# A change to a kernel

A Trainium2 kernel in raw Bass. Each change is traced through the code before it is run; then its result is given, and at the end why.

## The inputs

From the reference program:

~~~python
D_MODEL = 1024
BATCH = 1
SEQ = 512
DEPTH = 1
HEAD_DIM = 64
ROPE_DIM = HEAD_DIM // 4
ROPE_THETA = 500000.0
NORM_EPS = 1e-6
D_FF = 2816
NSA_HEADS = 8
NSA_KV_GROUPS = 2
NSA_HPG = NSA_HEADS // NSA_KV_GROUPS
CMP_BLOCK = 32
CMP_STRIDE = 16
CMP_HIDDEN = 2 * HEAD_DIM
SLC_BLOCK = 64
SLC_TOPN = 16
WIN = 512
Q_BLOCK = 128
FORCE = 1e9
DIL_PAIRS = ((128, 1), (512, 4), (2048, 16))
DIL_GROUPS = len(DIL_PAIRS)
DIL_HEADS = 4
DIL_BLOCK = 128
NSA_Q = NSA_HEADS * HEAD_DIM
NSA_KV = NSA_KV_GROUPS * HEAD_DIM
DIL_W = DIL_HEADS * HEAD_DIM
IN_SIZES = (NSA_Q, 6 * NSA_KV, 3 * NSA_HEADS, 3 * DIL_GROUPS * DIL_W, 2 * D_MODEL)
N_IN = sum(IN_SIZES)
NEG = -1e30
kernel_name = "hybrid_nsa_dilated_macaron_block"
_drawn_inputs = setup_inputs
def setup_inputs(seed: int = 0) -> dict:
    key = jax.random.key(seed)
    ks = jax.random.split(key, 20)
    f32 = jnp.float32
    def w(k, shape, fan_in):
        return jax.random.normal(k, shape, f32) * fan_in ** -0.5
    def gain(k, shape):
        return 1.0 + 0.02 * jax.random.normal(k, shape, f32)
    x = jax.random.normal(ks[0], (BATCH, SEQ, D_MODEL), f32)
    offset = jax.random.randint(ks[1], (BATCH, 1), 0, 4096, dtype=jnp.int32)
    positions = (offset + jnp.arange(SEQ, dtype=jnp.int32)[None, :]).astype(jnp.int32)
    return {
        "x": x,
        "positions": positions,
        "norm_ffn1": gain(ks[2], (DEPTH, D_MODEL)),
        "ffn1_w_in": w(ks[3], (DEPTH, D_MODEL, 2 * D_FF), D_MODEL),
        "ffn1_w_out": w(ks[4], (DEPTH, D_FF, D_MODEL), D_FF),
        "norm_mix": gain(ks[5], (DEPTH, D_MODEL)),
        "w_in": w(ks[6], (DEPTH, D_MODEL, N_IN), D_MODEL),
        "cmp_pos": 0.02 * jax.random.normal(ks[7], (DEPTH, 2, CMP_BLOCK, HEAD_DIM), f32),
        "cmp_w1": w(ks[8], (DEPTH, 2, CMP_BLOCK * HEAD_DIM, CMP_HIDDEN), CMP_BLOCK * HEAD_DIM),
        "cmp_w2": w(ks[9], (DEPTH, 2, CMP_HIDDEN, HEAD_DIM), CMP_HIDDEN),
        "w_branch_nsa": w(ks[10], (DEPTH, NSA_Q, D_MODEL), NSA_Q),
        "w_branch_dil": w(ks[11], (DEPTH, DIL_W, D_MODEL), DIL_W),
        "w_out": w(ks[12], (DEPTH, D_MODEL, D_MODEL), D_MODEL),
        "norm_ffn2": gain(ks[13], (DEPTH, D_MODEL)),
        "ffn2_w_in": w(ks[14], (DEPTH, D_MODEL, 2 * D_FF), D_MODEL),
        "ffn2_w_out": w(ks[15], (DEPTH, D_FF, D_MODEL), D_FF),
        "norm_final": gain(ks[16], (D_MODEL,)),
    }
def setup_inputs(seed=0):
    import zlib
    import numpy as np
    out = dict(_drawn_inputs(seed))
    spreads = {}
    factors = {'norm_ffn1': 6.455,
     'norm_mix': 8.0,
     'cmp_pos': 37.616,
     'norm_ffn2': 18.692,
     'norm_final': 8.163}
    for name, (base, spread) in spreads.items():
        noise = np.random.default_rng([zlib.crc32(name.encode()), seed]).standard_normal(out[name].shape)
        drawn = base * np.exp(spread * noise) if base else spread * noise
        out[name] = __import__('jax').numpy.asarray(drawn.astype(out[name].dtype))
    for name, factor in factors.items():
        out[name] = (out[name] * factor).astype(out[name].dtype)
    return out
~~~

## The kernel

This version passes the check below. Parts that the changes do not touch are left out, as marked.

~~~python
from contextlib import ExitStack
import numpy as np
import concourse.bass as bass
from concourse import mybir
ALU = mybir.AluOpType
ACT = mybir.ActivationFunctionType
AX = mybir.AxisListType
F32 = mybir.dt.float32
F32R = mybir.dt.float32r
BF16 = mybir.dt.bfloat16
I32 = mybir.dt.int32
P = 128
T = 512
D = 1024
FF = 2816
TT = T // P
# ... lines 17 to 19 left out
DH = 64
HPG = 4
NCMP = 31
NC = 32
# ... lines 24 to 28 left out
SCALE = DH ** -0.5
# ... lines 30 to 35 left out
CLS = 4
NEAR = 2 * P
# ... lines 38 to 40 left out
BANDCOL = CMPCOL + P
# ... lines 42 to 46 left out
def shape_constants():
# ... lines 48 to 62 left out
    n = np.arange(NC)[None, :]
    for qt in range(TT):
        ok = (n * 16 + 31 <= qt * P + q) & (n < NCMP)
        b[:, CMPCOL + qt * NC:CMPCOL + (qt + 1) * NC] = np.where(ok, 0, -BIG)
# ... lines 67 to 70 left out
def build(nc, x, positions, norm_ffn1, ffn1_w_in, ffn1_w_out, norm_mix, w_in, cmp_pos, cmp_w1, cmp_w2,
# ... lines 72 to 74 left out
    with outer:
        def sem(name):
            return outer.enter_context(nc.semaphore(name))
        def sb(name, shape, dt=F32, scope=outer):
            return scope.enter_context(nc.sbuf_tensor(name, shape, dt))
        xT = sb("xT", [P, KD, T])
# ... lines 81 to 86 left out
        xg_hi = sb("xg_hi", [P, KD, T], F32R)
        xg_lo = sb("xg_lo", [P, KD, T], F32R)
# ... lines 89 to 91 left out
        rstd_row = sb("rstd_row", [P, T])
        cos_t = sb("cos_t", [P, T])
        sin_t = sb("sin_t", [P, T])
        sumsq = sb("sumsq", [P, T])
        square = sb("square", [P, 2, T])
        tmp_a = sb("tmp_a", [P, T])
        tmp_b = sb("tmp_b", [P, T])
# ... lines 99 to 102 left out
        ident = const[:, 0:P]
        ones = const[:, P:2 * P]
        freq = const[:, 2 * P:2 * P + 1]
        with ExitStack() as scope:
            x_nat = sb("x_nat", [P, TT, D], F32, scope)
        with ExitStack() as scope:
            p_hi = sb("p_hi", [P, FT, T], F32R, scope)
            p_lo = sb("p_lo", [P, FT, T], F32R, scope)
        y_scope = ExitStack()
        y = sb("y", [P, 6, T], F32, y_scope)
        with ExitStack() as scope:
            pool = sb("pool", [P, 16, T], F32, scope)
# ... lines 115 to 125 stand in the diff
            hid_t = sb("hid_t", [P, 2, DH], F32, scope)
            v_stage = sb("v_stage", [P, TT, 256], F32, scope)
        with ExitStack() as scope:
            slots = [sb(f"slot_{i}", [P, T], F32R, scope) for i in range(28)]
        y_parts = [(slots[10 + c], slots[i]) for c, i in enumerate((3, 7, 8, 9, 16, 17))]
        merged = [(slots[18 + m], slots[i]) for m, i in enumerate((0, 1, 2, 4, 5, 6, 26, 27))]
# ... lines 132 to 137 stand in the diff
        def ktiles(w):
            return w.rearrange("(k p) c -> p k c", p=P)
        win = ktiles(w_in[0])
        MU = []
        def columns(cols, c):
            MU.append((c * len(cols) * KD, [((i * KD * c, KD, c), win[:, :, at:at + c])
                                            for i, at in enumerate(cols)], True))
# ... lines 145 to 147 left out
        MU.append((KD * VCOL, [((0, KD, VCOL), win[:, :, at:at + c], 0, to)
                               for at, c, to in ((KCOL + 3 * P, P, 0), (KCOL + 5 * P, P, P), (GCOL, NG, 2 * P))], True))
# ... lines 150 to 152 left out
        for u in range(2):
            MU.append((SLOT, [((i * KD * P, KD, P), wq[:, :, g, (2 * u + i) * DH:(2 * u + i + 1) * DH], 0, g * DH)
                              for i in range(2) for g in range(2)], True))
            U_Q.append(len(MU) - 1)
        U_VD = [columns([DCOL + 2 * DW + g * 256, DCOL + 2 * DW + g * 256 + P], P) for g in range(3)]
        def heads_swapped(cols):
            MU.append((SLOT, [((i * KD * P, KD, P), win[:, :, at + (DH - to):at + (DH - to) + DH], 0, to)
                              for i, at in enumerate(cols) for to in (0, DH)], True))
# ... lines 161 to 163 left out
        nsa_w = w_branch_nsa[0].rearrange("(g h d) c -> g d h c", g=2, d=DH)
# ... lines 165 to 171 left out
        for mm in range(KD // 2):
            gate_unit(2 * mm + 2)
            cs = slice(mm * 256, mm * 256 + 256)
            MU.append((6 * 256, [((0, 4, 256), nsa_w[0][:, :, cs], 0), ((0, 4, 256), nsa_w[1][:, :, cs], DH),
                                 ((1024, 2, 256), dil_w[:, :, cs])], True))
            U_BR[mm] = len(MU) - 1
            gate_unit(2 * mm + 3)
        wo = ktiles(w_out[0])
        U_WO = []
        for mm in range(KD // 2):
            cs = slice(mm * 256, mm * 256 + 256)
            MU.append((SLOT, [((h * 1024, 4, 256), wo[:, 4 * h:4 * h + 4, cs]) for h in range(2)], True))
            U_WO.append(len(MU) - 1)
# ... lines 185 to 189 left out
        total = [0, 0]
# ... lines 191 to 243 left out
        cmp_ready = sem("cmp_kv_ready")
        gate_ready = sem("gates_ready")
        scores_psum = sem("scores_in_psum")
        bias_ready = sem("minus_max_ready")
        exp_ready = sem("exp_ready")
        factor_ready = sem("factor_ready")
        scaled_ready = sem("probs_scaled")
        trans_psum = sem("probs_t_in_psum")
        pt_act = sem("probs_t_copied_by_scalar")
        pv_psum = sem("pv_in_psum")
        y_read = sem("y_read")
# ... lines 255 to 262 left out
        m_hi = sem("merged_hi_ready")
        m_lo = sem("merged_lo_ready")
        wo_psum = sem("w_out_in_psum")
        z_ready = sem("final_gained")
        fin_psum = sem("final_in_psum")
        fin_act = sem("final_by_scalar")
# ... lines 269 to 278 stand in the diff
        def spans(qts):
            ends = [0]
            for qt in qts:
                ends.append(ends[-1] + (qt + 1) * P)
            return [(qt, ends[j], (qt + 1) * P) for j, qt in enumerate(qts)]
        def width_of_item(it):
# ... lines 285 to 291 stand in the diff
        KDS = [13, 4]
        CH = [("t", U_CTOK, 0, "tok0"), ("t", U_CTOK, 1, "tok1"), ("t", U_K, 0, "ks"), ("t", U_K, 1, "kw")]
        CH += [("n", U_V, tt, "v") for tt in range(TT)]
        CH += [("t", U_Q[u], i, f"q{2 * u + i}") for u in range(2) for i in range(2)]
        N_CH1 = len(CH)
        CH += [("n", U_VD[g], tt, f"vd{g}") for g in range(3) for tt in range(TT)]
        CH += [("t", U_QK[0][g], i, f"{'qk'[i]}d0{g}") for g in range(3) for i in range(2)]
        N_CH2 = len(CH)
# ... lines 300 to 303 left out
        slot_of |= {f"q{i}": Q_RAW + i for i in range(4)}
        slot_of |= {f"{'qk'[i]}d{hp}{g}": (QD, KDS)[i][hp] + g for i in range(2) for hp in range(2) for g in range(3)}
        roped_slot = {n: (Q_ROPE + int(n[1]) if n[0] == "q" and len(n) == 2 else s)
# ... lines 307 to 317 left out
        def release(j):
# ... lines 319 to 331 left out
            return wo_psum, 2 * U_WO.index(u) + 2
# ... lines 333 to 344 left out
        STEPS += chunks(C_V, C_Q + 1) + [("gates",), ("chunk", C_Q + 1), ("chunk", C_Q + 2), ("hidden",), ("chunk", C_Q + 3),
                                         ("hidden_t",), ("chunk", N_CH1, (0, KD // 2)), ("cmp_kv",),
                                         ("chunk", N_CH1, (KD // 2, KD)), ("read_rest",), ("attend", 0, len(ITEMS))]
        def pieces_of(c):
            k = KD // 2 if CH[c][0] == "n" else KD // 4
            return [(c, at, at + k) for at in range(0, KD, k)]
        PIECES = [piece for c in range(N_PRE, len(CH)) for piece in pieces_of(c)]
        N_QKV = sum(c < N_CH3 for c, _, _ in PIECES)
        QKV_STEPS, LAST_STEP = N_NSA + 2, len(ITEMS) - 2
        FILL, done = {}, 0
        for n in range(-1, len(ITEMS)):
# ... lines 356 to 362 left out
            done += len(took)
        def filled(n):
            c, part = FILL.get(n, (0, (0, 0)))
            return c if part[1] == KD else None
        def fill_of(c):
# ... lines 368 to 374 stand in the diff
                unit = CH[filled(n)][1] + 2
                wanted = min([m for m in FILL if CH[FILL[m][0]][1] == unit], default=n + 3)
                for half in range(2):
                    SPLITS.setdefault(n + 1 + half + (wanted > n + 3), []).append((unit, half))
        def by_class(name):
            return name in ("vd1", "vd2")
        def roped_by_class(name):
            return name[1] == "d" and (name[0] == "q" or name[3] != "0")
        def bank_of(c):
            return 7 if c >= N_PRE else 5 if c == N_CH1 else c % 4
        def wo_bank(m):
            return m % 2 + (4 if m >= 4 else 0)
        def probs_t_of(n):
            if n < N_NSA:
                return probs_t[:, n % 2, :]
            return (probs_t[:, 0, :], probs_t[:, 1, :],
                    v_stage[:, :, :].rearrange("p t c -> p (t c)"))[(n - N_NSA) % 3]
        def wait_probs_t_free(eng, n):
            if n - N_NSA == 2:
                for tt in range(TT):
                    eng.wait_ge(class_landed[tt], 16 * CLS * 2)
            elif n - N_NSA > 2:
                eng.wait_ge(pv_psum, n - 2)
            elif n >= 2:
                eng.wait_ge(pv_psum, n - 1)
        def splits_y(n):
            return n - N_NSA - 9 if 0 <= n - N_NSA - 9 < 5 else None
        def merge_banks(m):
            return ((7, 2), 0) if m % 2 == 0 else ((6, 3), 4)
        def gate_args(m):
            return (tmp_a[:, :], tmp_b[:, :]) if m % 2 == 0 else (square[:, 0, :], square[:, 1, :])
        block = outer.enter_context(nc.Block())
        def load(sp, j, s, pieces):
            for piece in pieces:
                (at, k, c), src = piece[0], piece[1]
                p0 = piece[2] if len(piece) > 2 else 0
                rows = src.shape[0]
                dst = w_raw[p0:p0 + rows, s, at:at + k * c].rearrange("p (k c) -> p k c", k=k)
# ... lines 413 to 415 left out
        def sync_ffn(sp, base, wi, wd, before=None):
# ... lines 417 to 438 left out
        def _(sp):
            xv = x[0].rearrange("(t p) d -> p t d", p=P)
            def x_halves():
                for h in range(2):
                    cols = slice(h * D // 2, (h + 1) * D // 2)
# ... lines 444 to 446 left out
            for u, (_, pieces, _) in enumerate(MU):
# ... lines 448 to 450 left out
                if u == U_Q[0]:
                    sp.wait_ge(proj_read, 2)
                    for kv in range(2):
                        for par in range(2):
                            for g in range(2):
                                sp.dma_start(pool[par * DH:par * DH + DH, 12 + 2 * kv + g, 0:T - par],
                                             pool[g * DH:g * DH + DH, 10 + kv, par:T]).then_inc(tokens_landed, 16)
# ... lines 458 to 464 left out
        def pool_squares(pe, n):
            for m in range(KD if n < 3 else KD - 1):
                v = KD * n + m
                pe.wait_ge(sq_ready, v + 1)
                if m == 0:
                    if n:
                        pe.wait_ge(col_psum, n)
                    nc.gpsimd.tensor_copy(sumsq[:, :], square[:, m % 2, :]).then_inc(acc_done, 1)
                else:
                    pe.wait_ge(acc_done, v)
                    nc.gpsimd.tensor_tensor(sumsq[:, :], sumsq[:, :], square[:, m % 2, :], ALU.add).then_inc(acc_done, 1)
        def pool_rope(pl, c):
# ... lines 477 to 481 left out
            for at in (0, DH):
                for i, j in ((0, 8), (8, 0)):
                    pl.dma_start(tmp_a[at + i:at + i + 8, :], x[at + j:at + j + 8, :]).then_inc(swap_landed, 16)
            nc.gpsimd.tensor_tensor(tmp_b[:, :], x, cos_t[:, :], ALU.mult).then_inc(cos_ready, 1)
            pl.wait_ge(swap_landed, 64 * (r + 1))
            nc.gpsimd.tensor_tensor(tmp_a[:, :], tmp_a[:, :], sin_t[:, :], ALU.mult).then_inc(sin_ready, 1)
# ... lines 488 to 502 left out
        def _(pl):
# ... lines 504 to 507 left out
            pl.dma_start(cos_t[:, :].bitcast(I32), positions.broadcast_to([P, T])).then_inc(pos_landed, 16)
# ... lines 509 to 514 left out
            pl.dma_start(w2[:, :, :], cmp_w2[0].rearrange("v h d -> h v d")).then_inc(small_landed, 16)
            nc.gpsimd.memset(k_cmp[:, :], 0.0)
            nc.gpsimd.memset(probs_t[:, :, :], 0.0).then_inc(padded, 1)
# ... lines 518 to 524 left out
        def act_split(act, j, it=0):
# ... lines 526 to 533 left out
            nc.scalar.activation(w_hi[:, s, 0:w], w_raw[:, s, 0:w], ACT.Copy).then_inc(hi_ready, 1)
# ... lines 535 to 541 left out
        def act_split_first(act, h):
            act.wait_ge((half_landed, landed[0])[h], 32)
            nc.scalar.activation(first_half(w_hi, h), first_half(w_raw, h), ACT.Copy).then_inc((half_hi, hi_ready)[h], 1)
        def act_first_hi(act, m):
            act.wait_ge(xt_psum, m + 1)
            nc.scalar.activation(xg_hi[:, m, :], ps[:, m, :], ACT.Copy, scale=gains[:, 0, m:m + 1]).then_inc(g_hi, 1)
        def act_square(act, m):
# ... lines 549 to 553 left out
            nc.scalar.activation(square[:, m % 2, :], xT[:, m, :] if m < 2 else ps[:, m, :],
                                 ACT.Square).then_inc(sq_ready, 1)
        def act_gain(act, n, m0, it=0):
# ... lines 557 to 560 left out
            if n < 3:
                nc.scalar.activation(tile_of(xg_hi, m), tile_of(xT, m), ACT.Copy,
                                     scale=gains[:, n, bass.ds(m, 1)]).then_inc(g_hi, 1)
            nc.scalar.activation(square[:, m0 % 2, :], tile_of(xT, m), ACT.Square).then_inc(sq_ready, 1)
            if n == 3:
                nc.scalar.activation(tile_of(xT, m), tile_of(xT, m), ACT.Copy,
                                     scale=gains[:, n, bass.ds(m, 1)]).then_inc(z_ready, 1)
# ... lines 568 to 570 left out
        def act_ffn(act, i, base, norm):
            S = ffn_sems[i]
            def evac(f):
# ... lines 574 to 576 left out
                nc.scalar.activation(tile_of(p_hi, f), tmp_b[:, :], ACT.Copy).then_inc(S["prod_hi"], 1)
# ... lines 578 to 586 left out
            for s in range(2):
                act_split(act, base + FT + s)
                evac(FT - 2 + s)
                if i == 0 and s:
                    act.wait_ge(rope_args, 1)
                    nc.scalar.activation(sin_t[:, :], sin_t[:, :], ACT.Sin, scale=0.5).then_inc(rope_sines, 1)
# ... lines 593 to 601 left out
                act_gain(act, norm + 1, KD - 2 + ml)
                if ml == 0:
                    nc.scalar.activation(warm[:, :], ones[:, 0:1], ACT.Sqrt)
        def act_exp(act, n):
            it, e, b = ITEMS[n], n % 2, 2 * (n % 2)
            act.wait_ge(bias_ready, n + 1)
# ... lines 608 to 614 stand in the diff
                         for g in range(2) for j, (_, at, w) in enumerate(spans(it[3]))]
            else:
                nc.scalar.activation(probs[:, e, 0:T].rearrange("p (a k) -> p a k", a=2), ps[:, b:b + 2, 0:NEAR], ACT.Exp,
                                     bias=stat[:, e, 1, 0:1], scale=-1.0,
                                     accum_out=stat[:, e, 2, 0:1]).then_inc(exp_ready, 1)
                return
            for i, at, w, m, total in parts:
                last = nc.scalar.activation(probs[:, e, i * T + at:i * T + at + w], ps[:, b + i, at:at + w], ACT.Exp,
                                            bias=stat[:, e, 1, m:m + 1], scale=-1.0,
                                            accum_out=stat[:, e, 2, total:total + 1])
            last.then_inc(exp_ready, 1)
        def act_copy_probs(act, n):
            it, pt = ITEMS[n], probs_t_of(n)
            act.wait_ge(trans_psum, n + 1)
# ... lines 629 to 635 stand in the diff
            else:
                nc.scalar.activation(pt[:, 0:T], ps[:, 4, :], ACT.Copy).then_inc(pt_act, 1)
        def act_y(act, n):
            act.wait_ge(pv_psum, n + 1)
            src, dst = ps[:, 6, :], y[:, ends_pair(n), :]
            if n >= N_NSA:
                src, dst = src.rearrange("p (r i) -> p r i", r=CLS), dst.rearrange("p (i r) -> p r i", r=CLS)
            nc.scalar.activation(dst, src, ACT.Copy).then_inc(y_read, 1)
# ... lines 644 to 649 left out
        def act_split_y(act, c):
            act.wait_ge(y_read, c + 1)
            act.wait_ge(scores_psum, N_NSA + 8)
            nc.scalar.activation(y_parts[c][0][:, :], y[:, c, :], ACT.Copy).then_inc(y_hi_ready, 1)
# ... lines 654 to 670 left out
        def _(act):
# ... lines 672 to 675 left out
            nc.scalar.activation(warm[:, :], warm[:, :], ACT.Copy)
# ... lines 677 to 709 left out
            for m in range(KD):
# ... lines 711 to 713 left out
                nc.scalar.activation(merged[m][0][:, :], gate_args(m)[0], ACT.Copy).then_inc(m_hi, 1)
# ... lines 715 to 725 left out
            for tt in range(TT):
# ... lines 727 to 730 left out
                nc.scalar.activation(final_view(tt)[:, 0:T], ps[:, 2 * tt, :], ACT.Copy,
                                     scale=rstd_col[:, tt:tt + 1]).then_inc(fin_act, 1)
        chain = [0]
        def link(dve, ins):
            chain[0] += 1
            ins.then_inc(dve_chain, 1)
            dve.wait_ge(dve_chain, chain[0])
        V = nc.vector
        def dve_split(dve, j, it=0, half=None):
# ... lines 740 to 748 left out
        def dve_split_first(dve, h):
            dve.wait_ge((half_hi, hi_ready)[h], 1)
            V.tensor_tensor(first_half(w_lo, h), first_half(w_raw, h), first_half(w_hi, h).bitcast(F32),
                            ALU.subtract).then_inc((half_lo, lo_ready)[h], 1)
        def dve_gain(dve, n, m0, it=0):
            m, v = m0 + it, KD * n + m0 + it
            if n < 3:
                dve.wait_ge(g_hi, v + 1)
                V.scalar_tensor_tensor(out=tile_of(xg_lo, m), in0=tile_of(xT, m), scalar=gains[:, n, bass.ds(m, 1)],
                                       in1=tile_of(xg_hi, m).bitcast(F32), op0=ALU.mult,
                                       op1=ALU.subtract).then_inc(g_lo, 1)
        def dve_rstd(dve, n):
            var, std, inv, t = (norm_s[:, i, :] for i in range(4))
            dve.wait_ge(col_psum, n + 1)
            V.tensor_scalar(var, ps[:, 7, 0:2 * TT].rearrange("p (t two) -> p t two", two=2)[:, :, 0],
                            1.0 / D, EPS, ALU.mult, ALU.add).then_inc(var_ready, 1)
# ... lines 765 to 769 left out
            if n == 3:
                V.tensor_tensor(rstd_col[:, :], inv, t, ALU.mult).then_inc(row_ready, 1)
# ... lines 772 to 780 left out
        def dve_ffn(dve, i, base, norm):
            S = ffn_sems[i]
            def evac(f, s):
                dve.wait_ge(S["unit_done"], f + 1)
                V.tensor_tensor(tmp_a[:, :], ps[:, 2 * s, :], rstd_row[:, :], ALU.mult).then_inc(S["gate_scaled"], 1)
                if not (isinstance(f, int) and f == 0):
                    dve.wait_ge(S["prod_lo"], f)
                V.tensor_tensor(tmp_b[:, :], ps[:, 2 * s + 1, :], rstd_row[:, :], ALU.mult).then_inc(S["value_scaled"], 1)
                dve.wait_ge(S["silu_ready"], f + 1)
                dve.wait_ge(S["value_scaled"], f + 1)
                V.tensor_tensor(tmp_b[:, :], tmp_a[:, :], tmp_b[:, :], ALU.mult).then_inc(S["prod_ready"], 1)
                dve.wait_ge(S["prod_hi"], f + 1)
                V.tensor_tensor(tile_of(p_lo, f), tmp_b[:, :], tile_of(p_hi, f).bitcast(F32),
                                ALU.subtract).then_inc(S["prod_lo"], 1)
            def residual(m0, it=0):
                v = KD * (norm + 1) + m0 + it
                dve.wait_ge(S["unit_done"], FT + 2 * (m0 + it + 1))
                V.scalar_tensor_tensor(out=tile_of(xT, m0 + it), in0=ps[:, 4 + m0 % 2, :], scalar=0.5,
                                       in1=tile_of(xT, m0 + it), op0=ALU.mult, op1=ALU.add).then_inc(x_new, 1)
# ... lines 800 to 826 left out
        def dve_rope_tables(dve, part):
# ... lines 828 to 832 left out
            elif part == 1:
                turns = tmp_a[:, :]
                link(dve, V.tensor_scalar(turns, angle, float(1 / (2 * np.pi)), MAGIC, ALU.mult, ALU.add))
                link(dve, V.tensor_scalar(turns, turns, MAGIC, None, ALU.subtract))
                for piece in TWO_PI:
                    link(dve, V.scalar_tensor_tensor(out=angle, in0=turns, scalar=-piece, in1=angle,
                                                     op0=ALU.mult, op1=ALU.add))
                link(dve, V.scalar_tensor_tensor(out=turns, in0=angle, scalar=-1.0, in1=angle,
                                                 op0=ALU.mult, op1=ALU.max))
                V.tensor_scalar(cos_t[:, :], turns, -0.5, float(np.pi / 2), ALU.mult, ALU.add).then_inc(rope_args, 1)
                dve.wait_ge(rope_args, 1)
            else:
                dve.wait_ge(rope_sines, 2)
                link(dve, V.scalar_tensor_tensor(out=tmp_a[:, :], in0=sin_t[:, :], scalar=2.0, in1=cos_t[:, :],
                                                 op0=ALU.mult, op1=ALU.mult))
                link(dve, V.tensor_tensor(cos_t[:, :], sin_t[:, :], sin_t[:, :], ALU.mult))
                link(dve, V.tensor_scalar(cos_t[:, :], cos_t[:, :], -2.0, 1.0, ALU.mult, ALU.add))
                link(dve, V.tensor_copy(sin_t[:, :], tmp_a[:, :]))
        def dve_chunk(dve, c):
# ... lines 852 to 854 left out
            if kind == "n":
# ... lines 856 to 860 left out
                if name == "v":
                    V.tensor_scalar(gates[:, i, :], ps[:, b, 256:VCOL], rstd_col[:, i:i + 1], None, ALU.mult)
                V.tensor_scalar(dst, ps[:, b, 0:256], rstd_col[:, i:i + 1], None, ALU.mult).then_inc(proj_read, 1)
            elif name in ("gm0", "gm1", "gm2", "gm3"):
# ... lines 865 to 867 left out
                V.tensor_tensor(gate_args(m)[i], ps[:, b, :], rstd_row[:, :], ALU.mult).then_inc(proj_read, 1)
            else:
                V.tensor_tensor(pool[:, slot_of[name], :], ps[:, b, :], rstd_row[:, :], ALU.mult).then_inc(proj_read, 1)
        def dve_tokens(dve):
            dve.wait_ge(tokens_landed, 16 * 8)
            dve.wait_ge(padded, 1)
            for kv in range(2):
                for g in range(2):
                    tv = pool[:, 12 + 2 * kv + g, :].rearrange("p (n j two) -> p j n two", n=NC, j=8)
                    av = probs_t[:, kv, 0:2 * 512].rearrange("p (j g n) -> p j g n", j=16, g=2)
                    for h in range(2):
                        last = V.tensor_tensor(
                            av[:, 8 * h:8 * h + 8, g, 0:NCMP], tv[:, :, h:h + NCMP, 0],
                            pos_t[:, kv, 8 * h:8 * h + 8].unsqueeze(2).broadcast_to([P, 8, NCMP]), ALU.add)
            last.then_inc(tok_ready, 1)
        def near_and_far(c):
            at = BANDCOL + CLS - 1 - c
            apart = FARCOL - at
            return mask[:, at:at + 2 * apart].rearrange("p (a k) -> p a k", a=2)[:, :, 0:NEAR]
        def mask_and_top(scores, kept, least, top):
            return V.tensor_tensor_reduce(out=scores, in0=scores, in1=kept, scale=-SCALE, scalar=least,
                                          op0=ALU.add, op1=ALU.min, accum_out=top)
        def dve_prepare(dve, n):
# ... lines 891 to 904 stand in the diff
                    for j, (_, at, w) in enumerate(spans(it[3])):
                        last = mask_and_top(ps[:, b + g, at:at + w], mask[:, CAUSAL + P - w:CAUSAL + P],
                                            FAR, stat[:, e, 1, g * len(it[3]) + j:g * len(it[3]) + j + 1])
                last.then_inc(bias_ready, 1)
            else:
                mask_and_top(ps[:, b:b + 2, 0:NEAR], near_and_far(it[3]), FAR, stat[:, e, 1, 0:1]).then_inc(bias_ready, 1)
        def head_gates(hh, branch):
            return gates[:, :, :].rearrange("p q (g h b) -> p b h g q", g=2, b=3)[:, branch, hh, :, :]
        def dve_factor(dve, n):
# ... lines 914 to 928 stand in the diff
                link(dve, V.reciprocal(stat[:, e, 0, 0:n2], stat[:, e, 2, 0:n2]))
                V.tensor_tensor(stat[:, e, 3, 0:n2].rearrange("p (g j) -> p g j", g=2),
                                stat[:, e, 0, 0:n2].rearrange("p (g j) -> p g j", g=2),
                                head_gates(hh, 1 + i)[:, :, qts[0]:qts[-1] + 1], ALU.mult).then_inc(factor_ready, 1)
                dve.wait_ge(factor_ready, n + 1)
                for g in range(2):
                    for j, (_, at, w) in enumerate(spans(qts)):
                        v, col = probs[:, e, g * T + at:g * T + at + w], g * len(qts) + j
                        last = V.tensor_scalar(v, v, stat[:, e, 3, col:col + 1], None, ALU.mult)
                last.then_inc(scaled_ready, 1)
            else:
                V.reciprocal(stat[:, e, 3, 0:1], stat[:, e, 2, 0:1]).then_inc(factor_ready, 1)
                dve.wait_ge(factor_ready, n + 1)
                v = probs[:, e, 0:T]
                V.tensor_scalar(v, v, stat[:, e, 3, 0:1], None, ALU.mult).then_inc(scaled_ready, 1)
        def dve_split_y(dve, c):
            dve.wait_ge(y_hi_ready, c + 1)
            V.tensor_tensor(y_parts[c][1][:, :], y[:, c, :], y_parts[c][0][:, :].bitcast(F32),
                            ALU.subtract).then_inc(y_lo_ready, 1)
# ... lines 948 to 967 left out
        def _(dve):
# ... lines 969 to 975 left out
            for m in range(KD):
                dve.wait_ge(g_hi, m + 1)
                V.scalar_tensor_tensor(out=xg_lo[:, m, :], in0=ps[:, m, :], scalar=gains[:, 0, m:m + 1],
                                       in1=xg_hi[:, m, :].bitcast(F32), op0=ALU.mult, op1=ALU.subtract).then_inc(g_lo, 1)
# ... lines 980 to 988 left out
            for step in STEPS:
# ... lines 990 to 1003 left out
                    if c == C_Q:
                        dve_tokens(dve)
                elif step[0] == "hidden_t":
                    dve.wait_ge(hidt_psum, 1)
                    V.tensor_copy(hid_t[:, :, :].rearrange("p a c -> p (a c)"), ps[:, 7, 256:384]).then_inc(hidt_ready, 1)
# ... lines 1009 to 1015 stand in the diff
            for m in range(KD):
                if m % 2 == 0 and m + 2 < KD:
                    dve_split(dve, MIX0 + U_GM[m + 2] + 2)
                b0 = merge_banks(m)[1]
                ga, gb = gate_args(m)
                dve.wait_ge(sig_ready, m + 1)
                dve.wait_ge(br_psum, m + 1)
                V.tensor_tensor(ga, ps[:, b0, :], ga, ALU.mult)
                V.tensor_tensor(gb, ps[:, b0 + 1, :], gb, ALU.mult).then_inc(merge_read, 1)
# ... lines 1025 to 1027 left out
                V.tensor_tensor(merged[m][1][:, :], ga, merged[m][0][:, :].bitcast(F32),
                                ALU.subtract).then_inc(m_lo, 1)
                if m % 2:
                    dve_split(dve, MIX0 + U_BR[m // 2] + 2)
                if m + 2 < KD:
# ... lines 1033 to 1035 left out
                    V.tensor_tensor(ga, ps[:, g0, :], rstd_row[:, :], ALU.mult)
                    V.tensor_tensor(gb, ps[:, g1, :], rstd_row[:, :], ALU.mult).then_inc(gm_scaled, 1)
# ... lines 1038 to 1048 left out
            for tt in range(TT):
                dve.wait_ge(fin_psum, tt + 1)
                V.tensor_scalar(final_view(tt)[:, T:D], ps[:, 2 * tt + 1, :], rstd_col[:, tt:tt + 1], None,
                                ALU.mult).then_inc(fin_dve, 1)
        mm = nc.tensor.matmul
        def three_pass(out, pairs, before=None, first=True, final=True):
            for i, ((ah, al), (bh, bl)) in enumerate(pairs):
                if before:
                    before(i)
                mm(out, ah, bh, start=(first and i == 0), stop=False)
                mm(out, ah, bl, start=False, stop=False)
                last = mm(out, al, bh, start=False, stop=(final and i == len(pairs) - 1))
            return last
        def wtile(s, at, c=P):
            return w_hi[:, s, at:at + c], w_lo[:, s, at:at + c]
        def pe_col(pe, n):
# ... lines 1065 to 1067 left out
            for tt in range(TT):
                last = mm(ps[:, 7, 2 * tt:2 * tt + 2], sumsq[:, tt * P:tt * P + P], ones[:, 0:2], start=True, stop=True)
# ... lines 1070 to 1103 left out
        def pe_ffn(pe, i, base, norm):
# ... lines 1105 to 1137 left out
            def down(m0, it=0, first=False, between=None):
# ... lines 1139 to 1142 left out
                for h in range(2):
# ... lines 1144 to 1147 left out
                    for t in range(HALF):
                        (ah, al), f = wtile(sl, t * P), h * HALF + t
                        mm(bank, ah, p_hi[:, f, :], start=(f == 0), stop=False)
                        mm(bank, ah, p_lo[:, f, :], start=False, stop=False)
                        last = mm(bank, al, p_hi[:, f, :], start=False, stop=(f == FT - 1))
# ... lines 1153 to 1167 left out
        def pe_chunk(pe, c, part=(0, KD)):
# ... lines 1169 to 1171 left out
            if part[0] == 0 and c == N_PRE:
                pe.wait_ge(cmp_ready, 1)
# ... lines 1174 to 1188 left out
                last = three_pass(out_, [((tokens(xg_hi, k), tokens(xg_lo, k)), (wm(w_hi, k), wm(w_lo, k)))
                                         for k in range(*part)], first=part[0] == 0, final=part[1] == KD)
            if part[1] == KD:
                last.then_inc(proj_psum, 1)
        def pe_scores(pe, n):
            it, b = ITEMS[n], 2 * (n % 2)
# ... lines 1195 to 1209 stand in the diff
                _, hh, i, qts = it
                if i == 0 and qts[0] == 0:
                    pe.wait_ge(rope_done, 3 + hh)
                keys = (KS, KW)[i]
# ... lines 1214 to 1221 stand in the diff
            if n == N_NSA:
                pe.wait_ge(rope_done, ROPED.index(N_CH2))
            if n == N_NSA + 8:
                pe.wait_ge(rope_done, len(ROPED))
            cols = slice(c * P, c * P + P)
            for g, out_at, bank in ((0, 0, b), (1, 0, b + 1), (2, P, b + 1)):
                half = 1 - hl if g else hl
                rows = slice(half * DH, half * DH + DH)
                for j in range(TT):
                    near = max(j - 1, 0) * P
                    keys = cols if g else slice(near, near + NEAR)
                    last = mm(ps[32 * j:32 * j + 32, bank, out_at:out_at + (P if g else NEAR)],
                              pool[rows, QD[hp] + g, c * P + 32 * j:c * P + 32 * j + 32], pool[rows, KDS[hp] + g, keys],
                              start=(g != 2), stop=(g != 1))
            last.then_inc(scores_psum, 1)
        def pe_transpose_probs(pe, n):
            it, e = ITEMS[n], n % 2
            pe.wait_ge(scaled_ready, n + 1)
            if n:
                pe.wait_ge(pt_act, n)
            else:
                pe.wait_ge(proj_read, N_PRE)
# ... lines 1244 to 1251 stand in the diff
                for to, at in enumerate((1, 0, 2, 3)):
                    last = nc.tensor.transpose(ps[:, 4, to * P:to * P + P], probs[:, e, at * P:at * P + P], ident)
                last.then_inc(trans_psum, 1)
                return
            for i in range(2):
                for kt in range(width_of_item(it) // P):
# ... lines 1258 to 1285 stand in the diff
            if n == N_NSA + 1:
                for tt in range(TT):
                    pe.wait_ge(class_landed[tt], 16 * CLS * 2)
            terms = [(1, c, 0, P, lambda pt: pt[:, 2 * P:3 * P]), (2, c, 0, P, lambda pt: pt[:, 3 * P:4 * P]),
                     (0, 0, 0, 64, lambda pt: pt[:, P:P + 64])]
            terms += [(0, kt, 32 * kt, 64, lambda pt, kt=kt: pt[:, 32 * kt:32 * kt + 320].rearrange(
                "p (a k) -> p a k", a=2)[:, :, 0:32]) for kt in (1, 2)]
            terms.append((0, 3, 96, 32, lambda pt: pt[:, 96:P]))
            for j, (g, kt, at, w, part) in enumerate(terms):
                for h in range(2):
                    last = mm(ps[h * DH:h * DH + DH, 6, c * P + at:c * P + at + w],
                              v_dil[:, kt, g, hp * P + h * DH:hp * P + h * DH + DH],
                              part(probs_t_of(n - 1 + h)), start=(j == 0), stop=(j == len(terms) - 1))
            last.then_inc(pv_psum, 2)
# ... lines 1300 to 1303 left out
        def pe_attend(pe, a, b):
# ... lines 1305 to 1307 left out
            for n in range(a, b):
# ... lines 1309 to 1311 left out
                late = n > a + 1 and ITEMS[n - 1][0] == "cmp"
# ... lines 1313 to 1329 left out
        def _(pe):
            pe.wait_ge(cleared, 1)
            for _ in range(5):
                mm(ps[:, 6, :], tmp_b[:, 0:P], tmp_b[:, :], start=True, stop=True)
            pe.wait_ge(const_landed, 16)
            pe.wait_ge(vec_landed, 16 * 5)
            nc.tensor.transpose(ps[:, 7, 0:64], vec_rows[:, :], ident[0:64, 0:64]).then_inc(gains_psum, 1)
# ... lines 1337 to 1339 left out
            for step in STEPS:
# ... lines 1341 to 1353 left out
                elif step[0] == "hidden":
# ... lines 1355 to 1357 left out
                    for p in range(16):
                        for kv in range(2):
                            last = mm(ps[kv * DH:kv * DH + DH, 7, 0:P], probs_t[:, kv, p * DH:p * DH + DH],
                                      cmp_w1_tiles[kv][:, p, :], start=(p == 0), stop=(p == 15))
                    last.then_inc(hidden_psum, 1)
                elif step[0] == "hidden_t":
                    pe.wait_ge(hid_ready, 1)
                    nc.tensor.transpose(ps[:, 7, 256:256 + P], hid[:, :], ident).then_inc(hidt_psum, 1)
                elif step[0] == "cmp_kv":
                    pe.wait_ge(hidt_ready, 1)
                    pe.wait_ge(small_landed, 16 * 2)
                    for g in range(2):
# ... lines 1370 to 1377 stand in the diff
                    pe.wait_ge(cmp_ready, 1)
                elif step[0] == "attend":
                    if step[1] == 0:
                        pe.wait_ge(small_landed, 16 * 2)
                    pe_attend(pe, step[1], step[2])
            pe.wait_ge(exp_ready, len(ITEMS))
            pe.wait_ge(pt_act, len(ITEMS))
# ... lines 1385 to 1425 left out
            for tt in range(TT):
                mm(ps[:, 7, 2 * tt:2 * tt + 2], sumsq[:, tt * P:tt * P + P], ones[:, 0:2], start=(tt == 0), stop=False)
# ... lines 1428 to 1444 left out
def kernel(**inputs):
# ... lines 1446 to 1449 left out
    def give(name, a):
        arrays[name] = a
        args.append(nc.dram_tensor(name, a.shape, mybir.dt.from_np(a.dtype), kind="ExternalInput").ap())
# ... lines 1453 to 1457 left out
    args.append(nc.dram_tensor("out_0", (1, T, D), F32, kind="ExternalOutput").ap())
# ... lines 1459 to 1461 left out
~~~

## The check

Each version is built for the chip and then run in the instruction-level simulator with its race detector on. The run must end, and the outputs must be finite and agree with the reference within bounds. A version can fail by a data race, a semaphore race, a deadlock, NaN or inf, wrong values, a read of memory that it has not written, or a refusal by the build. The simulator fills memory that was never written with NaN and refuses most reads of bytes that still belong to an earlier tile.

## Change 1, to the kernel above

~~~diff
--- before.py
+++ after.py
@@ -115,11 +115,12 @@
             v_nsa = sb("v_nsa", [P, TT, 2, P], F32, scope)
             v_dil = sb("v_dil", [P, TT, 3, 256], F32, scope)
             k_cmp = sb("k_cmp", [P, P], F32, scope)
-            v_cmp = sb("v_cmp", [NC, 2, DH], F32, scope)
+            v_cmp = sb("v_cmp", [P, 2, DH], F32, scope)
             probs = sb("probs", [P, 2, 2 * T], F32, scope)
             probs_t = sb("probs_t", [P, 2, 2 * T], F32, scope)
             gates = sb("gates", [P, TT, 24], F32, scope)
             stat = sb("stat", [P, 2, 4, 8], F32, scope)
+            cmp_stat = sb("cmp_stat", [P, 4, 2 * TT * HPG], F32, scope)
             mask = sb("mask", [P, MASKS], BF16, scope)
             w2 = sb("w2", [P, 2, DH], F32, scope)
             hid = sb("hid", [P, P], F32, scope)
@@ -132,6 +133,7 @@
         y_scope.close()
         cmp_w1_tiles = [probs[:, :, :].rearrange("p a c -> p (a c)").rearrange("p (j h) -> p j h", h=P),
                         v_dil[:, :, :, :].rearrange("p a b c -> p (a b c)")[:, 0:SLOT].rearrange("p (j h) -> p j h", h=P)]
+        cmp_probs_t = square[:, :, :].rearrange("p g k -> p (g k)")
         ident_b = mask[:, 0:P]
         cmp_b = mask[:, CMPCOL:CMPCOL + P]
         ps = outer.enter_context(nc.psum_tensor("ps", [P, 8, T], F32))
@@ -269,10 +271,10 @@
         fin_dve = sem("final_by_vector")
         ITEMS = []
         for hh in range(HPG):
-            ITEMS.append(("cmp", hh))
             ITEMS += [("nsa", hh, i, qts) for qts in ((0, 1), (2,), (3,)) for i in range(2)]
+        ITEMS.insert(2, ("cmp", 0))
         N_NSA = len(ITEMS)
-        PER_HH = N_NSA // HPG
+        LAST_OF = [ITEMS.index(("nsa", hh, 1, (TT - 1,))) for hh in range(HPG)]
         for hp in range(2):
             for r in range(CLS):
                 ITEMS += [("dil", hp, hl, r) for hl in range(2)]
@@ -285,7 +287,7 @@
             return sum(w for _, _, w in spans(it[3]))
         def ends_pair(n):
             if n < N_NSA:
-                return n // PER_HH if n % PER_HH == PER_HH - 1 else None
+                return LAST_OF.index(n) if n in LAST_OF else None
             return 4 + (n - N_NSA) // 8 if (n - N_NSA) % 8 == 7 else None
         Q_ROPE, Q_RAW, KS, KW = 0, 4, 8, 9
         QD = [10, 0]
@@ -368,7 +370,7 @@
             return [n for n, (cc, _) in FILL.items() if cc == c]
         assert done == len(PIECES) and max(fill_of(N_CH2 - 1)) < N_NSA - 2 and max(fill_of(N_CH3 - 1)) < N_NSA + 5 \
             and max(FILL) < len(ITEMS) - 1
-        assert all(max(fill_of(N_CH2 + 2 * hh)) >= PER_HH * (hh + 1) - 3 for hh in range(3))
+        assert all(max(fill_of(N_CH2 + 2 * hh)) >= LAST_OF[hh] - 2 for hh in range(3))
         SPLITS = {0: [(CH[C_Q + 3][1] + 2, 0)], 1: [(CH[C_Q + 3][1] + 2, 1)]}
         for n in FILL:
             if filled(n) is not None and ends_unit(filled(n)):
@@ -608,7 +610,7 @@
             if n >= 2:
                 act.wait_ge(trans_psum, n - 1)
             if it[0] == "cmp":
-                nc.scalar.activation(probs[:, e, 0:2 * P], probs[:, e, 0:2 * P], ACT.Exp, scale=SCALE).then_inc(exp_ready, 1)
+                nc.scalar.activation(probs[:, e, :], probs[:, e, :], ACT.Exp, scale=SCALE).then_inc(exp_ready, 1)
                 return
             if it[0] == "nsa":
                 parts = [(g, at, w, g * len(it[3]) + j, g * len(it[3]) + j)
@@ -629,7 +631,8 @@
             wait_probs_t_free(act, n)
             both = pt[:, 0:2 * T].rearrange("p (g k) -> p g k", g=2)
             if it[0] == "cmp":
-                nc.scalar.activation(both[0:NC], ps[0:NC, 4:6, :], ACT.Copy).then_inc(pt_act, 1)
+                nc.scalar.activation(cmp_probs_t[:, :].rearrange("p (g k) -> p g k", g=2), ps[:, 4:6, :],
+                                     ACT.Copy).then_inc(pt_act, 1)
             elif it[0] == "nsa":
                 nk = width_of_item(it)
                 nc.scalar.activation(both[:, :, 0:nk], ps[:, 4:6, 0:nk], ACT.Copy).then_inc(pt_act, 1)
@@ -891,14 +894,13 @@
             it, e, b = ITEMS[n], n % 2, 2 * (n % 2)
             dve.wait_ge(scores_psum, n + 1)
             if it[0] == "cmp":
-                sc = ps[:, b:b + 2, :].rearrange("p g (q k) -> p g q k", q=TT)[:, :, :, 0:NC]
-                top = stat[:, e, 0, :].rearrange("p (g q) -> p g q", g=2)
+                sc = ps[:, b:b + 2, :].rearrange("p g (q n) -> p g q n", n=NC)
+                top = cmp_stat[:, 0, :].rearrange("p (g q) -> p g q", g=2)
                 link(dve, V.tensor_reduce(top, sc, AX.X, ALU.max))
-                link(dve, V.tensor_scalar(stat[:, e, 0, :], stat[:, e, 0, :], -1e28, None, ALU.max))
-                if n >= 2:
-                    dve.wait_ge(trans_psum, n - 1)
-                V.tensor_tensor(probs[:, e, 0:2 * P].rearrange("p (g q n) -> p g q n", g=2, q=TT), sc,
-                                top.unsqueeze(3).broadcast_to([P, 2, TT, NC]), ALU.subtract).then_inc(bias_ready, 1)
+                link(dve, V.tensor_scalar(cmp_stat[:, 0, :], cmp_stat[:, 0, :], -1e28, None, ALU.max))
+                dve.wait_ge(trans_psum, n - 1)
+                V.tensor_tensor(probs[:, e, :].rearrange("p (g q n) -> p g q n", g=2, n=NC), sc,
+                                top.unsqueeze(3).broadcast_to([P, 2, TT * HPG, NC]), ALU.subtract).then_inc(bias_ready, 1)
                 return
             if it[0] == "nsa":
                 for g in range(2):
@@ -914,15 +916,19 @@
             it, e = ITEMS[n], n % 2
             dve.wait_ge(exp_ready, n + 1)
             if it[0] == "cmp":
-                v = probs[:, e, 0:2 * P].rearrange("p (g q n) -> p g q n", g=2, q=TT)
-                total, factor = (stat[:, e, j, :].rearrange("p (g q) -> p g q", g=2) for j in (2, 3))
+                v = probs[:, e, :].rearrange("p (q n) -> p q n", n=NC)
+                inv, total, factor = (cmp_stat[:, j, :] for j in (1, 2, 3))
                 link(dve, V.tensor_reduce(total, v, AX.X, ALU.add))
-                link(dve, V.tensor_scalar(stat[:, e, 2, :], stat[:, e, 2, :], 0.5, None, ALU.max))
-                link(dve, V.reciprocal(stat[:, e, 0, :], stat[:, e, 2, :]))
-                inv = stat[:, e, 0, :].rearrange("p (g q) -> p g q", g=2)
-                V.tensor_tensor(factor, inv, head_gates(it[1], 0), ALU.mult).then_inc(factor_ready, 1)
+                link(dve, V.tensor_scalar(total, total, 0.5, None, ALU.max))
+                link(dve, V.reciprocal(inv, total))
+                inv4, factor4 = (t.rearrange("p (g q h) -> p g q h", g=2, h=HPG) for t in (inv, factor))
+                for g in range(2):
+                    last = V.tensor_tensor(factor4[:, g], inv4[:, g],
+                                           gates[:, :, :].rearrange("p q (g h b) -> p g b q h", g=2, b=3)[:, g, 0, :, :],
+                                           ALU.mult)
+                last.then_inc(factor_ready, 1)
                 dve.wait_ge(factor_ready, n + 1)
-                V.tensor_tensor(v, v, factor.unsqueeze(3).broadcast_to([P, 2, TT, NC]), ALU.mult).then_inc(scaled_ready, 1)
+                V.tensor_tensor(v, v, factor.unsqueeze(2).broadcast_to([P, 2 * TT * HPG, NC]), ALU.mult).then_inc(scaled_ready, 1)
             elif it[0] == "nsa":
                 _, hh, i, qts = it
                 n2 = 2 * len(qts)
@@ -1009,7 +1015,7 @@
                 elif step[0] == "cmp_kv":
                     dve.wait_ge(cmp_psum, 1)
                     V.tensor_copy(k_cmp[:, 0:NC], ps[:, 7, 384:384 + NC])
-                    V.tensor_copy(v_cmp[:, :, :].rearrange("p a c -> p (a c)"), ps[0:NC, 7, 0:P]).then_inc(cmp_ready, 1)
+                    V.tensor_copy(v_cmp[:, :, :].rearrange("p a c -> p (a c)"), ps[:, 7, 0:P]).then_inc(cmp_ready, 1)
                 elif step[0] == "attend":
                     dve_attend(dve, step[1], step[2])
             dve_split_y(dve, 5)
@@ -1195,15 +1201,17 @@
             if n >= 2:
                 pe.wait_ge(exp_ready, n - 1)
             if it[0] == "cmp":
-                hh = it[1]
                 for g in range(2):
-                    mm(ps[:, b + g, :].rearrange("p (q k) -> p q k", q=TT)[:, :, 0:NC], ident_b,
-                       cmp_b.rearrange("p (q n) -> p q n", q=TT), start=True, stop=False)
+                    mm(ps[:, b + g, :].rearrange("p (q h n) -> p q h n", q=TT, h=HPG), ident_b,
+                       cmp_b.rearrange("p (q n) -> p q n", q=TT).unsqueeze(2).broadcast_to([P, TT, HPG, NC]),
+                       start=True, stop=False)
                 for qt in range(TT):
-                    for g in range(2):
-                        rows = slice(g * DH, g * DH + DH)
-                        last = mm(ps[:, b + g, qt * P:qt * P + NC], pool[rows, Q_RAW + hh, qt * P:qt * P + P],
-                                  k_cmp[rows, 0:NC], start=False, stop=(qt == TT - 1))
+                    for hh in range(HPG):
+                        for g in range(2):
+                            rows = slice(g * DH, g * DH + DH)
+                            at = qt * P + hh * NC
+                            last = mm(ps[:, b + g, at:at + NC], pool[rows, Q_RAW + hh, qt * P:qt * P + P],
+                                      k_cmp[rows, 0:NC], start=False, stop=(at == T - NC))
                 last.then_inc(scores_psum, 1)
                 return
             if it[0] == "nsa":
@@ -1214,8 +1222,10 @@
                 for qt, at, w in spans(qts):
                     for g in range(2):
                         rows = slice(g * DH, g * DH + DH)
-                        last = mm(ps[:, b + g, at:at + w], pool[rows, Q_ROPE + hh, qt * P:qt * P + P],
-                                  pool[rows, keys, 0:w], start=(at == 0), stop=(qt == qts[-1]))
+                        for j in range(TT):
+                            last = mm(ps[32 * j:32 * j + 32, b + g, at:at + w],
+                                      pool[rows, Q_ROPE + hh, qt * P + 32 * j:qt * P + 32 * j + 32],
+                                      pool[rows, keys, 0:w], start=(at == 0), stop=(qt == qts[-1]))
                 last.then_inc(scores_psum, 1)
                 return
             _, hp, hl, c = it
@@ -1244,8 +1254,8 @@
             if it[0] == "cmp":
                 for g in range(2):
                     for qt in range(TT):
-                        at = (g * TT + qt) * NC
-                        last = nc.tensor.transpose(ps[0:NC, 4 + g, qt * P:qt * P + P], probs[:, e, at:at + NC], ident)
+                        at = (g * TT + qt) * P
+                        last = nc.tensor.transpose(ps[:, 4 + g, qt * P:qt * P + P], probs[:, e, at:at + P], ident)
                 last.then_inc(trans_psum, 1)
                 return
             if it[0] == "dil":
@@ -1258,28 +1268,35 @@
                     last = nc.tensor.transpose(ps[:, 4 + i, kt * P:kt * P + P],
                                                probs[:, e, i * T + kt * P:i * T + kt * P + P], ident)
             last.then_inc(trans_psum, 1)
+        def pe_cmp_values(hh, opens):
+            rows = slice(hh * NC, hh * NC + NC)
+            for at, w in ((0, T),) if opens else ((0, 2 * P), (2 * P, 2 * P)):
+                for g in range(2):
+                    last = mm(ps[g * DH:g * DH + DH, 6, at:at + w], v_cmp[rows, g, :],
+                              cmp_probs_t[rows, g * T + at:g * T + at + w], start=opens, stop=False)
+            return last
         def pe_values(pe, n):
             it, e = ITEMS[n], n % 2
             if it[0] == "dil" and it[2] == 0:
                 return
             pe.wait_ge(pt_act, n + 1)
-            pair = n // PER_HH if n < N_NSA else 4 + (n - N_NSA) // 8
+            pair = it[1] if n < N_NSA else 4 + (n - N_NSA) // 8
             if pair:
                 pe.wait_ge(y_read, pair)
             if it[0] == "cmp":
-                for g in range(2):
-                    last = mm(ps[g * DH:g * DH + DH, 6, :], v_cmp[:, g, :], probs_t[0:NC, e, g * T:g * T + T],
-                              start=True, stop=False)
-                last.then_inc(pv_psum, 1)
+                pe_cmp_values(0, False).then_inc(pv_psum, 1)
                 return
             if it[0] == "nsa":
                 _, hh, i, qts = it
+                opens = i == 0 and qts[0] == 0
+                if opens and hh:
+                    pe_cmp_values(hh, True)
                 for qt, at, w in spans(qts):
                     for kt in range(qt + 1):
                         for g in range(2):
                             last = mm(ps[g * DH:g * DH + DH, 6, qt * P:qt * P + P], v_nsa[:, kt, i, g * DH:g * DH + DH],
                                       probs_t[:, e, g * T + at + kt * P:g * T + at + kt * P + P],
-                                      start=False, stop=(i == 1 and kt == qt and qt == TT - 1))
+                                      start=(opens and hh == 0 and qt == 0), stop=(i == 1 and kt == qt and qt == TT - 1))
                 last.then_inc(pv_psum, 1)
                 return
             _, hp, hl, c = it
@@ -1370,8 +1387,9 @@
                         mm(ps[g * DH:g * DH + DH, 7, 384:384 + NC], w2[:, 0, :], hid_t[:, 0, g * NC:g * NC + NC],
                            start=True, stop=True)
                     for g in range(2):
-                        last = mm(ps[0:NC, 7, g * DH:g * DH + DH], hid_t[:, 1, g * NC:g * NC + NC], w2[:, 1, :],
-                                  start=True, stop=True)
+                        for hh in range(HPG):
+                            last = mm(ps[hh * NC:hh * NC + NC, 7, g * DH:g * DH + DH], hid_t[:, 1, g * NC:g * NC + NC],
+                                      w2[:, 1, :], start=True, stop=True)
                     last.then_inc(cmp_psum, 1)
                 elif step[0] == "read_rest":
                     pe.wait_ge(proj_read, N_CH1)
~~~

### Trace

1. Hunks in order.
   - `v_cmp` grows to 128 partitions. `cmp_stat` [P,4,32] is new.
   - `cmp_probs_t` is a new view of `square`.
   - `ITEMS` now holds one `("cmp", 0)` at index 2 and six nsa items per head. `PER_HH` becomes `LAST_OF`, with `ends_pair` and one assert to match.
   - `act_exp` and `act_copy_probs` handle a cmp item of full width, with banks 4 and 5 copied to `square`.
   - `dve_prepare` and `dve_factor` do all heads at once in `cmp_stat`.
   - The `cmp_kv` copy takes 128 partitions.
   - `pe_scores`: cmp scores cover four heads, and nsa scores are cut into 32-column tiles.
   - `pe_transpose_probs`: the cmp transposes are 128 wide.
   - `pe_values` gains `pe_cmp_values`, new `start` flags and `pair = it[1]`.
   - The `cmp_kv` matmuls write four copies.

2. Item numbers. There are 4*6+1 = 25 items, so `N_NSA` goes from 28 to 25. Head 0 holds items 0 to 6 (cmp is 2), head 1 holds 7 to 12, head 2 holds 13 to 18 and head 3 holds 19 to 24. `LAST_OF` = [6, 12, 18, 24]. `ends_pair` gives 0 to 3 there, and `y_read` reaches `pair` = 1 before item 7. The count agrees. `N_NSA` is now odd, which matters to anything that mixes `n % 2` with `n - N_NSA`; step 10 takes that up.

3. `v_cmp`. The loop `for hh in range(HPG)` writes `ps[hh * NC:hh * NC + NC, 7, ...]` at partitions 0, 32, 64 and 96 for both g, so all 128 partitions by 128 columns are written before `cmp_psum`. Each `start=True` clears only bits; the skill's PSUM page says the data stay. The k values at 384:416 are finished sums, so they survive. `V.tensor_copy(v_cmp..., ps[:, 7, 0:P])` therefore reads written bytes.

4. Cmp scores. The mask matmul opens banks b and b+1 over all 512 columns, with layout (q, h, n). The k matmuls then add at `at = qt * P + hh * NC`; the first is 0, a middle one (qt 1, hh 2) is 192, and the last is 480 = T - NC, where `stop` is set. They read raw q of all four heads at item 2. Is every `Q_RAW` slot written by then? `read_rest` has `pe.wait_ge(proj_read, N_CH1)`, and the q chunks lie below `N_CH1`, so that closes it. The two row tiles g write different banks.

5. Cmp softmax. `top` is [P,2,16], index 16g + 4qt + hh. The subtract has one PSUM operand and fills all 1024 columns of `probs[:, e, :]`, after `trans_psum >= 1`, which frees item 0's slot 0. In `dve_factor`, `inv4` as (g, q, h) meets gates as `p g b q h`, so the indices agree. A fully masked row is floored by -1e28 and its total by 0.5, so it stays finite. The links order the small reads.

6. Transposes and `square`. Chunk (g, qt) holds columns (hh, n), so transposed partition hh*32+n holds head hh. `pe_cmp_values` reads rows hh*32 of both `v_cmp` and `cmp_probs_t`, and these match. Who else writes `square` between items 2 and 19? `act_square`, `act_gain` for norm 1 and Pool's reads of those squares precede attention and reach it through `col_psum`; the later `act_gain` calls come after it. `gate_args` for odd m is reached by the gm chunks, which come after the QKV pieces, whose last lie near item 25 (the spreading lines are left out). They are ordered behind PE's item 19 reads through `proj_psum`. No clash is shown.

7. Bank 6 flags. Item 0 starts at qt 0 for g 0 and 1, covering all four quadrants; qt 1 finds clear bits and overwrites. Item 2 runs `pe_cmp_values(0, False)`: columns 0:256 add, and 256:512 overwrite on clear bits. Items 3 to 6 add. For heads 1 to 3, `pe_cmp_values(hh, True)` starts the full bank and everything after it adds. The sums are right. `pv_psum` still rises by one per nsa or cmp item.

8. Nsa score tiles. `ps[32 * j:32 * j + 32, ...]` starts at 0, 32, 64 and 96. `start=(at == 0)` clears that quadrant only; for qts (0,1) the at=128 write lands on clear bits. Legal and equal in value.

9. Pool slot reuse. Chunk `N_CH2 + 2*hh` overwrites the roped q of head hh. The assert bound stays at the last item minus 2, as before (7(hh+1)-3 was also last-2). Spreading over 27 steps places these chunks in the later teens and after, by estimate. Space grows by 512 bytes for `cmp_stat`; the total cannot be formed from the printed lines.

10. The `probs_t` slots at the nsa/dil border. Question: does item 25 reuse a slot that is still being read? `probs_t_of(24)` is `probs_t[:, 24 % 2, :]`, slot 0. `probs_t_of(25)` is the tuple at `(25 - 25) % 3` = 0, again slot 0. `wait_probs_t_free(act, 25)` has n - N_NSA = 0, so it takes `eng.wait_ge(pv_psum, n - 1)`, that is 24: values of items 0 to 23 only. Item 24's values need 25. Before the change, item 28 took slot 0, whose last user was item 26, and the wait of 27 covered exactly that; item 27 had slot 1. So the wait is one short now.

11. Does another order save it? ACT's copy also waits `trans_psum >= 26`, the transpose of item 25. If PE issues values(24) before transpose(25), that covers it, since the skill's tensor page has matmuls complete in program order. If transpose(25) comes first, ACT may write `probs_t[:, 0, 0:512]` while PE's item 24 matmuls read `probs_t[:, e, g * T + at + ...]` in the same bytes. The body of `pe_attend` is left out except `late = n > a + 1 and ITEMS[n - 1][0] == "cmp"`. Values(n-1) and transpose(n) both wait for `pt_act >= n`; a two-slot buffer guarded by `pv_psum >= n - 1` fits values that trail the next transpose, with `late` as the cmp exception. Item 24 is not cmp. `act_y(24)` waits `pv_psum >= 25`, but its place against the copy of 25 is left out too.

12. The neighbours. Item 26 uses slot 1, last used by 23, and waits 25: safe. Item 27 uses `v_stage` behind `class_landed`. Item 28 uses slot 0, last used by dil item 25, and waits 26; `pv_psum` jumps from 25 to 27, so the wait is met only after that pair. Only item 25 is exposed.

13. Weighing. Arithmetic, flags, operands and first writes all hold. The one fault met is ACT's copy of item 25 into slot 0 against PE's reads for item 24, guarded by a semaphore value one too low. It is real unless the unseen PE or ACT order happens to cover it. The forecast is a data race, with a pass as the alternative.

Verdict before the run: it fails with a data race (chance of passing: 36 in 100).

### Result

The version failed with a data race.

~~~text
RaceCondition: Single-core race (core 0)
WRITE(probs_t) without proper synchronization with prior op READ(probs_t) which is PE instruction #3176, but this WRITE is only synchronized with PE instructions through #3163.
Prior Instruction I-5302 :  PE Matmult wait:S[y_read]>=3 out=[dt.float32@ps_set+3456:[[4096, 64], [1, 128]]] in=[dt.float32@probs_t_set:[[2048, 128], [1, 128]], dt.float32@v_nsa_set+128:[[1024, 128], [1, 64]]] start_tensor_calc=False stop_tensor_calc=False tile_size=(128, 64) tile_position=(0, 0) 
Current Instruction I-1177 : ACT Activation wait:S[pv_in_psum]>=24 out=[dt.float32@probs_t_set:[[2048, 128], [1, 512]]] in=[dt.float32@ps_set+2048:[[4096, 128], [1, 512]], 0, 1, 0] func=ActivationFunctionType.Copy  update:S[probs_t_copied_by_scalar]++1
~~~

## Trying a fix

Step 10 found this: the ACT write waiting for `pv_in_psum` 24 is item 25's copy, and the PE read is item 24's, both in `probs_t` slot 0. Odd `N_NSA` demands that dilated items begin on slot 1; swapping the slots preserves two-item spacing, whereas a longer wait would forfeit it.

~~~diff
--- before.py
+++ after.py
@@ -390,5 +390,5 @@
             if n < N_NSA:
                 return probs_t[:, n % 2, :]
-            return (probs_t[:, 0, :], probs_t[:, 1, :],
+            return (probs_t[:, 1, :], probs_t[:, 0, :],
                     v_stage[:, :, :].rearrange("p t c -> p (t c)"))[(n - N_NSA) % 3]
         def wait_probs_t_free(eng, n):
~~~

Item 25 now takes slot 1, last read by item 23, which its wait of 24 covers. Item 26 takes slot 0, last read by item 24, and waits for 25. Items 28 and 29 reuse these slots behind the joint values of items 25 and 26, which bring the count to 27. For dil items, copies and value matmuls both call `probs_t_of`, so they agree. Space and counts are unchanged; the remaining risk is a fault hidden in left-out lines. Chance of passing: 85 in 100.

The patched version passed the check.

The pass confirms that swapping the slots removes the reported race and that no other fault shows in the simulator; the patched version was not run on a chip. The patch cures the fault: item 25's wait of 24 now covers slot 1's last reader. No wait is added, and no part of the change is given up. The fixed order of the two slots suits only an odd `N_NSA`; an even one would need the former order back.

## Why change 1 failed

The rule is that a copy into a slot of `probs_t` must be ordered after the slot's last reader. The wait of `n - 1` in `wait_probs_t_free` counts the values of items up to `n - 2`, so it gives that only while item `n` does not take the slot of item `n - 1`, across the border between nsa and dil items too. With `N_NSA` at 28 the alternation held there, because the last nsa item used slot 1 and the first dil item slot 0.

A chip would likely be harmed: the overview page of the Trainium skill says engines run independently unless a semaphore orders them, and here none does. Where the copy lands before the reads, item 25's probabilities would stand in for some of item 24's in head 3's output (not run).

The trace in hindsight. The forecast was right. Steps 10 and 11 decided it: the slot shared by the two border items, and the doubt whether another order saves it. Step 11 rested on the left-out body of `pe_attend` and inferred that the values trail the next transpose; the result settles that no unseen order covers the pair.

Step 12, "Only item 25 is exposed", holds on recount: in the failing version item 26 takes slot 1, last read by item 23, and waits for 25. Item 28 takes slot 0, last read by item 25, whose values come with item 26's, so a wait of 26 covers it.

Step 6's spreading lines and step 9's estimate stay open in print; the pass of the patched version shows that no clash arises there and that the asserts and the space hold, but not where the chunks fall.

To carry over. When a change alters the count of items before a hand-over between two buffer rotations, recompute the slot of the last item before and the first item after, and check that the semaphore value awaited, or another order, covers that slot's last reader.
